# A change to a kernel

A Trainium2 kernel in raw Bass. Each change is traced through the code before it is run; then its result is given, and at the end why.

## The inputs

From the reference program:

~~~python
D_MODEL = 1024
BATCH = 1
SEQ = 512
DEPTH = 2
CHUNK = 64
Q_BLOCK = 128
N_HEADS = 8
QK_NOPE_DIM = 128
QK_ROPE_DIM = 64
V_HEAD_DIM = 128
Q_LORA_RANK = 512
KV_LORA_RANK = 256
ROPE_THETA = 10000.0
MAX_POS_OFFSET = 16384
CONV_WIDTH = 3
D_FF = ((8 * D_MODEL // 3 + 255) // 256) * 256
RMS_EPS = 1e-6
N_MLA_LAYERS = (DEPTH + 1) // 2
N_CONV_LAYERS = DEPTH // 2
MLA_IN_DIM = Q_LORA_RANK + KV_LORA_RANK + QK_ROPE_DIM
kernel_name = "hybrid_mla_shortconv_swiglu_trunk"
_drawn_inputs = setup_inputs
def setup_inputs(seed: int = 0) -> dict:
    key = jax.random.key(seed)
    ks = jax.random.split(key, 24)
    def w(k, shape, fan_in):
        return jax.random.normal(k, shape, jnp.float32) * (fan_in ** -0.5)
    def gain(k, shape):
        return 1.0 + 0.05 * jax.random.normal(k, shape, jnp.float32)
    x = jax.random.normal(ks[0], (BATCH, SEQ, D_MODEL), jnp.float32)
    offset = jax.random.randint(ks[1], (BATCH, 1), 0, MAX_POS_OFFSET, dtype=jnp.int32)
    positions = (offset + jnp.arange(SEQ, dtype=jnp.int32)[None, :]).astype(jnp.int32)
    L_a, L_b = N_MLA_LAYERS, N_CONV_LAYERS
    return {
        "x": x,
        "positions": positions,
        "mla_norm": gain(ks[2], (L_a, D_MODEL)),
        "mla_w_in": w(ks[3], (L_a, D_MODEL, MLA_IN_DIM), D_MODEL),
        "mla_g_cq": gain(ks[4], (L_a, Q_LORA_RANK)),
        "mla_g_ckv": gain(ks[5], (L_a, KV_LORA_RANK)),
        "mla_w_uq": w(ks[6], (L_a, Q_LORA_RANK, N_HEADS * (QK_NOPE_DIM + QK_ROPE_DIM)), Q_LORA_RANK),
        "mla_w_ukv": w(ks[7], (L_a, KV_LORA_RANK, N_HEADS * (QK_NOPE_DIM + V_HEAD_DIM)), KV_LORA_RANK),
        "mla_w_o": w(ks[8], (L_a, N_HEADS * V_HEAD_DIM, D_MODEL), N_HEADS * V_HEAD_DIM),
        "conv_norm": gain(ks[9], (L_b, D_MODEL)),
        "conv_w_in": w(ks[10], (L_b, D_MODEL, 3 * D_MODEL), D_MODEL),
        "conv_w": w(ks[11], (L_b, CONV_WIDTH, D_MODEL), CONV_WIDTH),
        "conv_w_out": w(ks[12], (L_b, D_MODEL, D_MODEL), D_MODEL),
        "ffn_norm": gain(ks[13], (DEPTH, D_MODEL)),
        "ffn_w_gate": w(ks[14], (DEPTH, D_MODEL, D_FF), D_MODEL),
        "ffn_w_up": w(ks[15], (DEPTH, D_MODEL, D_FF), D_MODEL),
        "ffn_w_down": w(ks[16], (DEPTH, D_FF, D_MODEL), D_FF),
        "final_norm": gain(ks[17], (D_MODEL,)),
    }
def setup_inputs(seed=0):
    import zlib
    import numpy as np
    out = dict(_drawn_inputs(seed))
    spreads = {}
    factors = {'mla_norm': 3.256,
     'mla_g_cq': 5.611,
     'mla_g_ckv': 3.639,
     'ffn_norm': 3.196,
     'conv_norm': 4.398}
    for name, (base, spread) in spreads.items():
        noise = np.random.default_rng([zlib.crc32(name.encode()), seed]).standard_normal(out[name].shape)
        drawn = base * np.exp(spread * noise) if base else spread * noise
        out[name] = __import__('jax').numpy.asarray(drawn.astype(out[name].dtype))
    for name, factor in factors.items():
        out[name] = (out[name] * factor).astype(out[name].dtype)
    return out
~~~

## The kernel

This version passes the check below. Parts that the changes do not touch are left out, as marked.

~~~python
from collections import Counter
from contextlib import ExitStack, contextmanager
import math
import numpy as np
import concourse.bass as bass
from concourse import mybir
F32 = mybir.dt.float32
F32R = mybir.dt.float32r
I32 = mybir.dt.int32
ALU = mybir.AluOpType
ACT = mybir.ActivationFunctionType
AX_X = mybir.AxisListType.X
ds = bass.ds
P = 128
SEQ = 512
TOK = SEQ // P
D = 1024
KD = D // P
HEADS, NOPE, ROPE, VDIM = 8, 128, 64, 128
QRANK, KVRANK = 512, 256
KQ, KKV = QRANK // P, KVRANK // P
D_FF = (8 * D // 3 + 255) // 256 * 256
KF = D_FF // P
CONV = 3
EPS = 1e-6
SCALE = 1.0 / math.sqrt(NOPE + ROPE)
HALF = ROPE // 2
SLOT = KD * 2 * P
PAIRS = HEADS // 2
DOWN_K = [range(0, 8), range(8, 16), range(16, KF)]
# ... lines 31 to 40 left out
FREQ, SIGN, HALF_PI, HEAD_MASK = N_VEC, N_VEC + 1, N_VEC + 2, N_VEC + 3
N_COLS = N_VEC + 5
# ... lines 43 to 52 left out
HT = SEQ // 2
BLOCK = K_PAIRS * P
X_B11, X_B12, X_B21, X_B22, X_T1, X_T2, X_T3, X_T4, X_FORMS = range(9)
X_PAIR = X_FORMS * HT
# ... lines 57 to 66 left out
CONV_AT = HEAD_OUT_AT = (INNER_AT, INNER_AT + KD * TILE_BYTES)
SIN_AT, SQ_AT, SOFTMAX_AT = (INNER_AT + (2 * KD + i) * TILE_BYTES for i in range(3))
ARENA = INNER_AT + KF * TILE_BYTES
PI_BELOW = 3.1415925
ROUND = 1.5 * 2.0 ** 23
FIRST_K = ((0, 1), (1, 2), (2, 3), (3, 5), (5, KD))
FIRST_N = 3 * P
FIRST_PIECES = [(int(k0 >= 5), (k0 - 5 * (k0 >= 5)) * FIRST_N, (k1 - 5 * (k0 >= 5)) * FIRST_N) for k0, k1 in FIRST_K]
WARM_UP = 13
MASKED = -float(2.0 ** 93)
Q_BANKS, K_BANKS, V_BANKS, TURNED, HEAD_BANKS = (4, 5, 6), (1, 2), (4, 5), ((7, 0, 7, 0), (7, 0, 6, 0)), (3, 7)
# ... lines 78 to 83 stand in the diff
    rest, parts = 2 * math.pi, []
    for _ in range(2):
        exponent = math.floor(math.log2(rest))
        unit = 2.0 ** (exponent - 11)
        parts.append(math.floor(rest / unit) * unit)
        rest -= parts[-1]
    return parts + [rest]
class Tally:
    def __init__(self):
        self.base, self.here, self.per, self.i = Counter(), Counter(), {}, None
    def add(self, name, k=1):
        self.here[name] += k
        return self.now(name)
# ... lines 97 to 101 left out
    def loop(self, engine, rounds, **per):
        self.base, self.here = self.base + self.here, Counter()
        with engine.Fori(0, rounds) as i:
            self.per, self.i = per, i
            yield i
            assert dict(+self.here) == per, (dict(self.here), per)
        self.base += Counter({k: v * rounds for k, v in per.items()})
        self.here, self.per, self.i = Counter(), {}, None
# ... lines 110 to 115 left out
def build(nc, x, head_in, positions, weights_in, out):
    with ExitStack() as ctx:
        def sb(name, cols, dt=F32):
            return ctx.enter_context(nc.sbuf_tensor(name, [P, cols], dt))
        def sem(name):
            return ctx.enter_context(nc.semaphore(name))
# ... lines 122 to 125 left out
        vec, xT = head[:, 0:N_COLS], head[:, N_COLS:N_COLS + KD * SEQ]
# ... lines 127 to 145 left out
        work = sb("work", 6 * SEQ)
        cos = sb("cos", SEQ)
        rstd = sb("rstd", SEQ)
        acc = sb("acc", SEQ)
        ident, ones = sb("ident", P), sb("ones", P)
        row_max, exp_bias, row_sum, row_inv = (placed(n, SOFTMAX_AT + 32 * i, 8, F32)
                                               for i, n in enumerate(("row_max", "exp_bias", "row_sum", "row_inv")))
        (token_rms, token_sum, x_scale, x_scale2, latent_sum, latent_rms, latent_scale, query_sum, query_scale) = (
            numbers[:, k * TOK:(k + 1) * TOK] for k in range(9))
        eps, act_scratch = numbers[:, 9 * TOK:9 * TOK + 1], numbers[:, 9 * TOK + 1:9 * TOK + 2]
        bank = [ctx.enter_context(nc.psum_tensor(f"bank{b}", [P, SEQ], F32)) for b in range(8)]
        A, MID, HEAD_OUT = (a_hi, a_lo), (mid_hi, mid_lo), (oo_hi, oo_lo)
        CONV_IN, INNER, X = (u_hi, u_lo), (inner_hi, inner_lo), (x_hi, x_lo)
        LATENT = tuple(t[:, CKV:CKV + KKV * SEQ] for t in HEAD_OUT)
        def tile(t, m, n=SEQ):
            return t[:, m * SEQ:m * SEQ + n]
        x_tokens = [work[:, j % 3 * D:(j % 3 + 1) * D] for j in range(TOK)]
        query_squares = [acc[:, :], sq[:, :], work[:, 3 * SEQ:4 * SEQ], work[:, 4 * SEQ:5 * SEQ]]
        def piece(t, i):
            s, c0, c1 = FIRST_PIECES[i]
# ... lines 166 to 171 stand in the diff
        copies = [[t[:, g * HT:(g + 1) * HT] for t in (work[:, 5 * SEQ:6 * SEQ], acc, cos)] for g in range(2)]
        def gate_half(m, half):
            return work[:, (3 + m) * SEQ + half * HT:(3 + m) * SEQ + (half + 1) * HT]
        def gain(name, m):
            return vec[:, ds(m + VEC[name], 1)] if not isinstance(m, int) else vec[:, VEC[name] + m:VEC[name] + m + 1]
        SWAPPED = ((slice(0, ROPE), slice(ROPE, P)), (slice(ROPE, P), slice(0, ROPE)))
        def tap(t, m):
            return vec[:, VEC["conv_w"] + t * KD + m:VEC["conv_w"] + t * KD + m + 1]
# ... lines 180 to 192 left out
        w_split = [sem(f"w_split{s}") for s in range(2)]
        piece_split[3], piece_split[4] = w_split
        chunk_done = [sem(f"chunk_done{s}") for s in range(2)]
        drained = [sem(f"drained{b}") for b in range(8)]
        operand_ready = sem("operand_ready")
# ... lines 198 to 201 left out
        squares_added = sem("squares_added")
        stat_summed = sem("stat_summed")
# ... lines 204 to 207 left out
        tile_summed = sem("tile_summed")
# ... lines 209 to 215 left out
        scores_done = sem("scores_done")
        max_ready = sem("max_ready")
        rotary_done = sem("rotary_done")
        first_query_done = sem("first_query_done")
        inverse_ready = sem("inverse_ready")
        probs_ready = sem("probs_ready")
# ... lines 222 to 228 stand in the diff
        formed = [sem(f"formed{s}") for s in range(2)]
        sums_hi = [sem(f"sums_hi{s}") for s in range(2)]
        sums_split = [sem(f"sums_split{s}") for s in range(2)]
        product_done = {n: sem(f"product{n}_done") for n in (1, 2, 3, 5, 6)}
        product_copied = sem("product_copied")
        x_scaled, x_formed, x_hi_made, x_split = sem("x_scaled"), sem("x_formed"), sem("x_hi_made"), sem("x_split")
        gate_scaled, result_added = sem("gate_scaled"), sem("result_added")
        inner_ready = sem("inner_ready")
        step = sem("step")
# ... lines 238 to 240 left out
        def _(sp):
# ... lines 242 to 245 left out
            def load(s, c, n=SLOT):
                wait(sp, w_split[s], T.add(f"slot{s}") - 1)
# ... lines 248 to 277 left out
            for j in range(TOK - 1):
                sp.wait_ge(left_ready, j + 1)
                sp.wait_ge(right_ready, j + 1)
                sp.dma_start(out[j * P:(j + 1) * P, :], xT[:, j * D:(j + 1) * D]).then_inc(out_stored, 16)
            for half, ready in ((1, right_ready), (0, left_ready)):
                sp.wait_ge(ready, TOK)
                sp.dma_start(out[(TOK - 1) * P:, half * SEQ:(half + 1) * SEQ], y_half(TOK - 1, half)).then_inc(out_stored, 16)
            sp.wait_ge(out_stored, 16 * (TOK + 1))
        @block.gpsimd
        def _(pool):
# ... lines 288 to 290 left out
            def do(instruction):
                instruction.then_inc(own, 1)
                n[0] += 1
                pool.wait_ge(own, n[0])
# ... lines 295 to 297 left out
            def add_query_squares(m):
# ... lines 299 to 301 left out
                pool.tensor_tensor(acc[:, :], acc[:, :], query_squares[m], ALU.add).then_inc(query_squares_added, 1)
# ... lines 303 to 327 left out
        def _(pe):
            T = Tally()
            def open_bank(b):
                wait(pe, drained[b], T.add(f"b{b}") - 1)
            def taken(b):
                pe.wait_ge(drained[b], T.now(f"b{b}"))
            def product(o, lhs, rhs, start, stop):
                pe.matmul(o, lhs[0], rhs[0], start=start, stop=False, skip_group_check=True)
                pe.matmul(o, lhs[0], rhs[1], start=False, stop=False, skip_group_check=True)
                return pe.matmul(o, lhs[1], rhs[0], start=False, stop=stop, skip_group_check=True)
            def slot(s, c0):
                return w_hi[s][:, c0:c0 + P], w_lo[s][:, c0:c0 + P]
            def operand(buf, k):
                if buf is X:
                    c = k // 2 * X_PAIR + k % 2 * SEQ
                    return x_hi[:, c:c + SEQ], x_lo[:, c:c + SEQ]
                return tile(buf[0], k), tile(buf[1], k)
            def chunk(s, banks, buf, ks=range(KD), first=True, last=True, ready=None, n0=0):
                pe.wait_ge(w_split[s], T.add(f"slot{s}"))
                if first:
                    for b in banks:
                        open_bank(b)
                k_tiles(s, banks, buf, ks, first, last, ready, n0).then_inc(chunk_done[s], 1)
            def k_tiles(s, banks, buf, ks, first, last, ready=None, n0=0):
                for n, k in enumerate(ks):
# ... lines 353 to 356 left out
                    for m, b in enumerate(banks):
                        mm = product(bank[b][:, :], slot(s, ((n0 + n) * len(banks) + m) * P), operand(buf, k),
                                     first and n == 0, last and n == len(ks) - 1)
                return mm
            def stat(b, tiles):
                if tiles:
                    pe.wait_ge(squares_added, T.add("added", tiles))
                open_bank(b)
                pe.matmul(bank[b][:, :], ones[:, :], acc[:, :], start=True, stop=True).then_inc(stat_summed, 1)
            def token_stat(b, squares):
                open_bank(b)
                for j in range(TOK):
                    mm = pe.matmul(bank[b][:, j:j + 1], squares[:, j * P:(j + 1) * P], ones[:, 0:1], start=True, stop=True)
                mm.then_inc(stat_summed, 1)
            def spread(b, diagonals):
                open_bank(b)
                for j in range(TOK):
                    pe.wait_ge(token_scales, T.add("scales"))
                    mm = pe.matmul(bank[b][:, j * P:(j + 1) * P], ones[:, :], diagonals[:, j * P:(j + 1) * P], start=True, stop=True)
# ... lines 376 to 384 left out
            for i, (k0, k1) in enumerate(FIRST_K):
                s, c0, _ = FIRST_PIECES[i]
                pe.wait_ge(piece_split[i], 1)
                mm = k_tiles(s, first_banks, A, range(k0, k1), k0 == 0, k1 == KD, 0, n0=c0 // FIRST_N)
# ... lines 389 to 406 left out
            made = KD
            def key(s, h):
                b = K_BANKS[h]
                open_bank(b)
                for k in range(KKV):
                    mm = product(bank[b][:, :], slot(s, (k * 4 + h) * P), operand(LATENT, k), k == 0, k == KKV - 1)
# ... lines 413 to 415 left out
            def query(s, m, latents=None):
                b = Q_BANKS[m]
                open_bank(b)
                for k in range(KQ):
                    if latents is not None:
                        pe.wait_ge(drained[latents[k][0]], latents[k][1])
                    mm = product(bank[b][:, :], slot(s, (k * 3 + m) * P), operand(A, k), k == 0, k == KQ - 1)
# ... lines 423 to 428 left out
            def values(s):
                for j in range(TOK):
# ... lines 431 to 433 left out
                    for k in range(KKV):
                        c = tuple(t[:, k * SEQ + j * P:k * SEQ + (j + 1) * P] for t in LATENT)
                        wv = tuple(t[:, (k * 4 + 2) * P:(k * 4 + 4) * P] for t in (w_hi[s], w_lo[s]))
                        mm = product(bank[b][:, j % 2 * 2 * VDIM:(j % 2 + 1) * 2 * VDIM], c, wv, k == 0, k == KKV - 1)
# ... lines 438 to 456 left out
            def turn(h, tiles):
                for qi in tiles:
# ... lines 459 to 461 left out
                    for j in range(qi + 1):
                        p0 = PROB[h][qi] + j * P
                        tr = pe.transpose(bank[b][:, j * P:(j + 1) * P], work[:, p0:p0 + P], ident[:, :])
                    tr.then_inc(probs_turned, 1)
                return [(TURNED[h][qi], T.now(f"b{TURNED[h][qi]}")) for qi in tiles]
            def heads(turned, values_taken):
                for b, n in values_taken:
                    pe.wait_ge(drained[b], n)
                for h, o in enumerate(HEAD_BANKS):
# ... lines 471 to 473 left out
                    for j in range(TOK):
                        v0, p0, n = VV + (j * 2 + h) * VDIM, PT[h] + j * SEQ, SEQ - j * P
                        mm = product(bank[o][:, j * P:], tuple(t[:, v0:v0 + VDIM] for t in MID),
# ... lines 477 to 493 left out
            with T.loop(pe, PAIRS - 1, slot0=1, slot1=1, rope=1, probs=8, **ROUND_USES):
                values_taken = [(b, T.now(f"b{b}")) for b in V_BANKS]
                scores()
                pe.wait_ge(w_split[0], T.add("slot0"))
# ... lines 498 to 503 left out
                pe.wait_ge(w_split[1], T.add("slot1"))
# ... lines 505 to 511 left out
            def output(s, m, ks):
# ... lines 513 to 515 left out
                for k in ks:
                    mm = product(bank[b][:, :], slot(s, (k * 2 + m) * P), operand(HEAD_OUT, k), k == 0, k == HEADS - 1)
                return mm
            early, half = range(HEADS - 2), (HEADS - 2) // 2
            pe.wait_ge(w_split[0], T.add("slot0"))
# ... lines 521 to 524 left out
            pe.wait_ge(w_split[1], T.add("slot1"))
# ... lines 526 to 535 left out
            output(0, 1, last_two).then_inc(chunk_done[0], 1)
            output(1, 1, early[half:])
            output(1, 0, last_two)
            output(1, 1, last_two).then_inc(chunk_done[1], 1)
            for s in range(2):
                chunk(s, W_O_BANKS[s], HEAD_OUT)
            def winograd(s, b0):
                p, q, r, t = b0, b0 + 1, b0 + 2, b0 + 3
                def block_product(b, weights, block, form, start):
                    for k in range(K_PAIRS):
                        c, n = block * BLOCK + k * P, k * X_PAIR + form * HT
                        mm = product(bank[b][:, 0:HT], tuple(w[:, c:c + P] for w in weights),
                                     tuple(x[:, n:n + HT] for x in X), start and k == 0, k == K_PAIRS - 1)
                    return mm
                blocks, block_sums = (block_hi[s], block_lo[s]), (s_hi[s], s_lo[s])
                pe.wait_ge(w_split[s], T.add(f"slot{s}"))
                for b in range(b0, b0 + 4):
                    open_bank(b)
                block_product(p, blocks, 1, X_B11, True).then_inc(product_done[1], 1)
                pe.wait_ge(sums_split[s], T.add(f"sums{s}"))
                block_product(q, block_sums, 0, X_T1, True).then_inc(product_done[5], 1)
                block_product(r, blocks, 2, X_B21, True).then_inc(product_done[2], 1)
                pe.wait_ge(product_copied, T.add("copied"))
                block_product(p, block_sums, 1, X_T2, False).then_inc(product_done[6], 1)
                pe.wait_ge(product_copied, T.add("copied"))
                block_product(q, block_sums, 2, X_B22, False).then_inc(product_done[3], 1)
# ... lines 562 to 568 stand in the diff
                pe.wait_ge(x_split, T.add("x", 2 * K_PAIRS))
                with T.loop(pe, KF // 2 - 1, slot0=1, slot1=1, sums0=1, sums1=1, copied=6,
# ... lines 571 to 589 stand in the diff
                chunk(c % 2, [2 * (c % 3), 2 * (c % 3) + 1], A, ready=made if c == 0 else None)
                if c == 0:
                    stat(6, KD)
            made += KD
            with T.loop(pe, 2, slot0=1, slot1=1, b0=1, b1=1, b2=1, b3=1):
# ... lines 595 to 617 stand in the diff
            def split(s, n=SLOT):
                k = T.add(f"slot{s}")
                act.wait_ge(raw_loaded[s], (k - 1) * 16)
                act.wait_ge(chunk_done[s], k - 1)
                act.activation(w_hi[s][:, 0:n], raw[s][:, 0:n], ACT.Copy).then_inc(hi_split[s], 1)
            def rms(b, width):
                act.wait_ge(stat_summed, T.add("stat"))
                act.activation(bank[b][:, :], bank[b][:, :], ACT.Sqrt, bias=eps[:, 0:1], scale=1.0 / width).then_inc(rms_done, 1)
            def token_rms_of(b, width):
                act.wait_ge(stat_summed, T.add("stat"))
                act.activation(token_rms[:, :], bank[b][:, 0:TOK], ACT.Sqrt, bias=eps[:, 0:1], scale=1.0 / width).then_inc(drained[b], 1)
            def take(dst, src, scale=1.0):
                act.activation(dst, src, ACT.Copy, scale=scale).then_inc(hi_taken, 1)
            def square(src, dst, ring):
                if ring:
                    wait(act, squares_added, max(0, T.add("added") - ring))
                act.activation(dst, src, ACT.Square).then_inc(squared, 1)
# ... lines 635 to 646 left out
            def idle_sqrt():
                act.activation(act_scratch[:, :], eps[:, :], ACT.Sqrt)
# ... lines 649 to 656 left out
            def token_squares(js):
                for j in js:
                    act.wait_ge(tokens_loaded[j], 16)
                    act.activation(x_tokens[j], x_tokens[j], ACT.Square, accum_out=token_sum[:, j:j + 1]).then_inc(tokens_squared, 1)
            token_squares(range(TOK - 1))
            act.wait_ge(chunk_done[1], 1)
            for b, squares in zip(LATENT_BANKS, (acc, sq)):
                act.activation(squares[:, :], bank[b][:, :], ACT.Square).then_inc(latent_squared, 1)
            token_squares([TOK - 1])
            act.wait_ge(tokens_squared, TOK)
            act.activation(token_rms[:, :], token_sum[:, :], ACT.Sqrt, bias=eps[:, 0:1], scale=1.0 / D).then_inc(rms_done, 1)
            act.wait_ge(drained[7], T.add("b7"))
            act.activation(latent_rms[:, :], latent_sum[:, :], ACT.Sqrt, bias=eps[:, 0:1], scale=1.0 / KVRANK).then_inc(rms_done, 1)
            split(1)
            act.wait_ge(rms_spread, 1)
            act.activation(sq[:, :], bank[7][:, :], ACT.Copy).then_inc(drained[7], 1)
            act.wait_ge(rms_spread, 2)
            act.activation(rstd[:, :], bank[0][:, :], ACT.Copy).then_inc(drained[0], 1)
            act.wait_ge(angles_ready, 1)
            act.activation(sin[:, :], cos[:, :], ACT.Sin, scale=vec[:, SIGN:SIGN + 1]).then_inc(trig_done, 1)
            act.activation(cos[:, :], cos[:, :], ACT.Abs).then_inc(trig_done, 1)
            act.wait_ge(trig_done, 2)
            act.activation(cos[:, :], cos[:, :], ACT.Sin, bias=vec[:, HALF_PI:HALF_PI + 1], scale=-1.0).then_inc(trig_done, 1)
            idle_sqrt()
            for t, b in enumerate(LATENT_BANKS):
                act.wait_ge(drained[b], T.add(f"b{b}"))
# ... lines 683 to 697 left out
            for h in range(2):
                act.activation(tile(a_lo, KQ + KKV + h), tile(work, 2), ACT.Copy,
                               scale=vec[:, HEAD_MASK + h:HEAD_MASK + h + 1]).then_inc(key_ready, 1)
# ... lines 701 to 708 left out
            def queries(s):
                for h in range(2):
                    if h == 0:
                        act.wait_ge(first_query_done, T.add("query"))
                    else:
                        act.wait_ge(chunk_done[s], T.now(f"slot{s}"))
                    take(tile(mid_hi[:, QN:], h), bank[Q_BANKS[h]][:, :])
            def values(s):
                act.wait_ge(chunk_done[s], T.now(f"slot{s}"))
                for h, b in enumerate(V_BANKS):
                    take(tile(mid_hi[:, VV:], h), bank[b][:, :])
            def exps(h):
                for qi in range(TOK):
                    act.wait_ge(max_ready, T.add("max"))
                    k, L = h * TOK + qi, (qi + 1) * P
                    act.activation(work[:, PROB[h][qi]:PROB[h][qi] + L], bank[qi][:, 0:L], ACT.Exp, bias=exp_bias[:, k:k + 1],
                                   scale=query_scale[:, qi:qi + 1], accum_out=row_sum[:, k:k + 1]).then_inc(drained[qi], 1)
            def normalised(h):
                for qi in range(TOK):
                    act.wait_ge(inverse_ready, T.add("inverse"))
                    k, pr = h * TOK + qi, work[:, PROB[h][qi]:PROB[h][qi] + (qi + 1) * P]
                    act.activation(pr, pr, ACT.Copy, scale=row_inv[:, k:k + 1]).then_inc(probs_ready, 1)
# ... lines 731 to 743 left out
            act.wait_ge(drained[7], T.add("b7"))
            act.activation(token_rms[:, :], query_sum[:, :], ACT.Sqrt, bias=eps[:, 0:1], scale=1.0 / QRANK).then_inc(rms_done, 1)
# ... lines 746 to 770 left out
            banks_used(dict(b0=6, b1=2, b2=2, b3=3, b6=1, b7=4))
            def residuals(banks, per, sizes, last=False, norm=None):
                chunks = KD // 2 * per
                for c in range(chunks):
                    pair, s = c // per, c % 2
                    if norm:
                        x_operands(pair, banks[pair % len(banks)], norm, lambda: split(s, sizes[0]))
# ... lines 778 to 785 stand in the diff
            def x_operands(k, banks, norm, split_next):
                buf, half = x_form[k % 2], X_PAIR // 2
                def part_hi(n):
                    cols = slice(k * X_PAIR + n * half, k * X_PAIR + (n + 1) * half)
                    act.activation(x_hi[:, cols], buf[:, n * half:(n + 1) * half], ACT.Copy).then_inc(x_hi_made, 1)
                if k < K_PAIRS - 1:
# ... lines 792 to 794 left out
                for h, b in enumerate(banks):
                    act.wait_ge(drained[b], T.add(f"b{b}"))
                    act.activation(tile(buf, h), tile(xT, 2 * k + h), ACT.Copy, scale=gain(norm, 2 * k + h)).then_inc(x_scaled, 1)
                act.wait_ge(x_scaled, T.add("scaled", 2))
                part_hi(0)
                for h in range(2):
                    square(tile(xT, 2 * k + h), tile(work, 4 + h), 2)
# ... lines 802 to 807 left out
            def silu(m):
                act.wait_ge(gate_scaled, T.add("gated"))
                act.activation(tile(work, 3 + m), tile(work, 3 + m), ACT.Silu).then_inc(silu_done, 1)
            def blocks_hi(s):
                k = T.add(f"slot{s}")
                act.wait_ge(formed[s], T.add(f"formed{s}"))
                act.wait_ge(chunk_done[s], k - 1)
# ... lines 815 to 817 left out
            def copy(g, n):
                b = (GATE_BANK, UP_BANK)[g] + (n == 5)
                act.wait_ge(product_done[n], T.add(f"p{n}"))
                act.activation(copies[g][(1, 5, 6).index(n)], bank[b][:, 0:HT], ACT.Copy).then_inc(product_copied, 1)
            def copy_last(g):
                b = (GATE_BANK, UP_BANK)[g]
                act.wait_ge(drained[b + 2], T.add(f"b{b + 2}"))
                act.wait_ge(chunk_done[g], T.now(f"slot{g}"))
                act.activation(copies[g][0], bank[b][:, 0:HT], ACT.Copy).then_inc(drained[b], 1)
                T.add(f"b{b}")
            def inner_his(ms, ready):
                for m in ms:
                    if m > 1:
                        act.wait_ge(inner_ready, ready + m - 1)
# ... lines 832 to 853 left out
            def ffn(layer):
                idle_sqrt()
                rms(4, D)
                blocks_hi(0)
                sums_hi_of(0)
                act.wait_ge(drained[1], T.add("b1"))
                for m in range(2):
                    act.activation(tile(work, 3 + m), tile(work, 3 + m), ACT.Silu).then_inc(silu_done, 1)
                banks_used(dict(b0=1, b2=1, b3=1, b4=1))
                rest = KF // 2 - 1
                gate(copy_first=True)
                up()
                with T.loop(act, rest - 2, slot0=1, slot1=1, formed0=1, formed1=1, p1=2, p5=2, p6=2, gated=2, b0=1, b2=1, b4=1, b6=1):
                    gate()
                    up()
                gate()
                split(0)
                copy(1, 1)
                copy(1, 5)
                silu(0)
                silu(1)
                ready = layer * (KF - 2)
                inner_his(range(2), ready)
                copy(1, 6)
                inner_his(range(2, HELD), ready)
                copy_last(1)
                inner_his(range(HELD, 12), ready)
                split(1)
                inner_his(range(12, KF), ready)
                banks_used({f"b{b}": rest for g in (GATE_BANK, UP_BANK) for b in (g + 1, g + 3)})
                residuals(DOWN_BANKS, 3, DOWN_AHEAD, layer == 1)
            residuals(W_O_BANKS, 1, [SLOT], norm="ffn_norm0")
            ffn(0)
            for c in range(12):
                if c % 3 == 2:
                    for b in range(2):
                        act.wait_ge(drained[4 + b], T.add(f"b{4 + b}"))
                        act.activation(tile(work, 2 + b), tile(work, 4 + b), ACT.Copy,
                                       scale=tap(CONV - 1, c // 3 * 2 + b)).then_inc(taps_started, 1)
                split(c % 2)
                if c == 0:
                    rms(6, D)
# ... lines 896 to 906 stand in the diff
            def do(instruction):
                instruction.then_inc(step, 1)
                T.add("step")
            def settle():
                v.wait_ge(step, T.now("step"))
            def drain(b, instruction):
                instruction.then_inc(drained[b], 1)
                T.add(f"b{b}")
            def ready(instruction):
                instruction.then_inc(operand_ready, 1)
                T.add("operand")
            def all_ready():
                v.wait_ge(operand_ready, T.now("operand"))
            def landed(*banks):
                for b in banks:
                    v.wait_ge(drained[b], T.now(f"b{b}"))
            def done(s):
                v.wait_ge(chunk_done[s], T.now(f"slot{s}"))
            def split(s, n=SLOT):
                v.wait_ge(hi_split[s], T.add(f"slot{s}") - 1)
                v.tensor_tensor(w_lo[s][:, 0:n], raw[s][:, 0:n], w_hi[s][:, 0:n], ALU.subtract).then_inc(w_split[s], 1)
# ... lines 928 to 936 left out
            def clear_acc():
                wait(v, squares_added, T.now("added"))
                do(v.memset(acc[:, :], 0.0))
                settle()
            def add_squares(buffers):
                for buf in buffers:
                    wait(v, squares_added, T.now("added"))
                    v.wait_ge(squared, T.add("squared"))
                    T.add("added")
                    v.tensor_tensor(acc[:, :], acc[:, :], buf, ALU.add).then_inc(squares_added, 1)
            def inverse_rms(b):
                v.wait_ge(rms_done, T.add("rms"))
                drain(b, v.reciprocal(rstd[:, :], bank[b][:, :]))
                landed(b)
            def scaled(m, b):
                drain(b, v.tensor_tensor(tile(work, m), bank[b][:, :], rstd[:, :], ALU.mult))
# ... lines 953 to 956 left out
            def rotate(dst, tmp, src, b=None):
                do(v.tensor_tensor(dst, src, cos[:, :], ALU.mult))
                for to, of in SWAPPED:
                    part = v.tensor_tensor(tmp[to, :], src[of, :], sin[of, :], ALU.mult)
                    if to.start and b is not None:
                        drain(b, part)
# ... lines 963 to 968 left out
            def diagonals(dst, scale):
                for j in range(TOK):
                    v.tensor_scalar(dst[:, j * P:(j + 1) * P], ident[:, :], scale[:, j:j + 1], None, ALU.mult).then_inc(token_scales, 1)
# ... lines 972 to 975 left out
            v.memset(ones[:, :], 1.0).then_inc(ones_made, 1)
# ... lines 977 to 1143 left out
            def added():
                v.wait_ge(result_added, T.now("result"))
            def next_operands(ms, name):
                added()
                if name:
                    normed(name, ms)
                add_squares([tile(work, 4), tile(work, 5)])
            def x_forms(k):
                buf = x_form[k % 2]
# ... lines 1153 to 1160 left out
            def x_rest_of(k, n):
                half = X_PAIR // 2
# ... lines 1163 to 1165 left out
            def mixer_out(all_banks):
                for c in range(K_PAIRS):
                    banks = all_banks[c % 2]
# ... lines 1169 to 1218 left out
            def top_right(g, dst):
# ... lines 1220 to 1222 left out
                drain(b, v.tensor_tensor(dst(0, 1), bank[b][:, 0:HT], copies[g][2], ALU.add))
            def bottom(g, dst):
                done(g)
                b = (GATE_BANK, UP_BANK)[g]
                v.wait_ge(drained[b], T.add(f"b{b}"))
                do(v.tensor_tensor(dst(1, 1), copies[g][0], copies[g][1], ALU.add))
                drain(b + 3, v.tensor_tensor(dst(1, 0), bank[b + 3][:, 0:HT], copies[g][0], ALU.add))
            def inner_product(f, m, banks):
# ... lines 1231 to 1233 left out
                v.tensor_tensor(t, t, tile(work, 3 + m), ALU.mult).then_inc(inner_ready, 1)
# ... lines 1235 to 1271 left out
            def ffn(name):
                plain_round()
                with T.loop(v, KF // 2 - 2, slot0=1, slot1=1, sums0=1, sums1=1, copied=6, p2=2, p3=2, silu=2,
                            inner=2, step=8, b0=1, b1=1, b2=1, b3=1, b4=1, b5=1, b6=1, b7=1) as i:
                    winograd_round(i * 2 + 2)
                winograd_round(KF - 2, last=True)
                clear_acc()
                inner_rests(range(HELD, 12))
                split(1)
                inner_rests(range(12, KF))
                def weigh(ms):
                    for m in ms:
                        v.tensor_scalar(final_x(m), tile(xT, m), gain("final_norm", m), None, ALU.mult).then_inc(weighted, 1)
                def down_round(m, last):
                    for c in range(6):
                        if c % 3 == 2:
                            pair = c // 3
                            banks, ms = DOWN_BANKS[pair], [m + (2 * pair + k) for k in range(2)]
                            v.wait_ge(tile_summed, T.add("summed"))
                            add_scaled(banks[0], ms[0])
                            if last and pair == 1:
# ... lines 1293 to 1306 stand in the diff
                            v.wait_ge(w_split[c % 2], T.now(f"slot{c % 2}"))
                        if last and c == 2:
                            weigh(range(KD // 2))
                        if last and c == 3:
                            weigh(range(KD // 2, KD - 2))
                if name:
                    with T.loop(v, 2, slot0=3, slot1=3, summed=2, result=4, b4=1, b5=1, b6=1, b7=1, step=4, squared=4, added=4, operand=4) as i:
                        down_round(i * 4, False)
                else:
                    down_round(0, False)
                    down_round(4, True)
            clear_acc()
            mixer_out(W_O_BANKS)
            ffn("conv_norm")
            for c in range(12):
# ... lines 1322 to 1332 left out
                if part == 1:
# ... lines 1334 to 1336 left out
                    settle()
                if part < 2:
                    continue
                for b in range(2):
                    drain(4 + b, v.tensor_tensor(u[b], bank[4 + b][:, :], y[b], ALU.mult))
                landed(0, 1, 4, 5)
                for b in range(2):
                    v.wait_ge(taps_started, m + b + 1)
                    do(v.scalar_tensor_tensor(y[b][:, 1:], u[b][:, 0:SEQ - 1], tap(CONV - 2, m + b), y[b][:, 1:], ALU.mult, ALU.add))
                settle()
                for b in range(2):
                    do(v.scalar_tensor_tensor(y[b][:, 2:], u[b][:, 0:SEQ - 2], tap(CONV - 3, m + b), y[b][:, 2:], ALU.mult, ALU.add))
                settle()
                for b in range(2):
                    do(v.tensor_tensor(B[b], B[b], y[b], ALU.mult))
                settle()
                inner_operands(m, 0)
# ... lines 1354 to 1365 stand in the diff
    a = chunk.reshape(P, K_PAIRS, 2, 2, P)
    return np.concatenate([a[:, :, k, m].reshape(P, -1) for k, m in ((0, 1), (0, 0), (1, 0), (1, 1))], axis=1)
def weight_stream(w):
    def span(c0, n=2 * P):
        return list(range(c0, c0 + n))
    w_in, uq, ukv = w["mla_w_in"][0], w["mla_w_uq"][0], w["mla_w_ukv"][0]
    rotary = QRANK + KVRANK
    first = columns(w_in, span(QRANK) + span(rotary, HALF) * 2 + span(rotary + HALF, HALF) * 2)
    yield first[:, :5 * FIRST_N]
    yield first[:, 5 * FIRST_N:]
    yield columns(w_in, span(0))
    yield columns(w_in, span(2 * P))
    def pair(weight, h, parts):
        return columns(weight, [c for at, n in parts for g in (h, h + 1) for c in span(g * sum(n for _, n in parts) + at, n)])
    queries = [pair(uq, h, ((0, NOPE), (NOPE, HALF), (NOPE + HALF, HALF))) for h in range(0, HEADS, 2)]
    latents = [pair(ukv, h, ((0, NOPE), (NOPE, VDIM))) for h in range(0, HEADS, 2)]
# ... lines 1382 to 1385 left out
    for layer in range(2):
# ... lines 1387 to 1392 left out
        for f in range(KF // 2):
            for part in ("ffn_w_gate", "ffn_w_up"):
                chunk = columns(w[part][layer], span(f * 2 * P))
# ... lines 1396 to 1399 left out
def kernel(**inputs):
# ... lines 1401 to 1403 left out
    chunks = list(weight_stream(w))
    weights = np.zeros((len(chunks), P, SLOT), np.float32)
    for c, chunk in enumerate(chunks):
# ... lines 1407 to 1424 left out
    result = run_bass_kernel_spmd(nc, [arrays], core_ids=[0])
    return result.results[0]["out"][None]
~~~

## The check

Each version is built for the chip and then run in the instruction-level simulator with its race detector on. The run must end, and the outputs must be finite and agree with the reference within bounds. A version can fail by a data race, a semaphore race, a deadlock, NaN or inf, wrong values, a read of memory that it has not written, or a refusal by the build. The simulator fills memory that was never written with NaN and refuses most reads of bytes that still belong to an earlier tile. The race detector takes semaphore waits and drains, with what follows from them, as order. Queue order serves between TensorE's matmuls and transposes, except in the row-tile case below; on another engine it does not order a compute instruction's write after an earlier compute instruction's read, whatever the distance. It also counts as data races, when nothing orders them, two engines on one PSUM bank and 32-partition quadrant, reads included; two matmuls from different row tiles of one tiling mode into one bank and quadrant; and two Pool instructions in which different Q7 cores both read or both write the same 16 partitions, the cores being counted from each operand's start partition. A wait on an engine's compute instruction covers its earlier compute instructions. Most reads of SBUF or PSUM bytes last written under another tensor's name are refused, padding included.

## Change 1, to the kernel above

~~~diff
--- before.py
+++ after.py
@@ -78,6 +78,7 @@
 LATENT_BANKS, KEY_BANK, CQ_BANKS = (4, 5), 6, (1, 2, 0, 3)
 W_O_BANKS, DOWN_BANKS, CONV_OUT_BANKS = ((4, 5), (2, 6)), ((4, 5), (6, 7)), ((0, 1), (2, 3))
 GATE_BANK, UP_BANK = 4, 0
+LEFT_BANKS, HALF_BANKS = (4, 5, 7, 6), (7, 3)
 ROUND_USES = dict(b0=6, b1=3, b2=3, b3=3, b4=2, b5=2, b6=2, b7=4)
 PROB = [[h * 1280 + x for x in (0, 128, 384, 768)] for h in range(2)]
 def two_pi_parts():
@@ -166,6 +167,8 @@
             return t[s][:, c0:c1]
         def final_x(m):
             return raw[m // TOK][:, m % TOK * SEQ:(m % TOK + 1) * SEQ]
+        def half_of(t, h):
+            return t[:, h * HT:(h + 1) * HT]
         def y_half(j, half):
             return xT[:, j * D + half * SEQ:j * D + (half + 1) * SEQ]
         sums = work[:, 0:3 * BLOCK]
@@ -222,7 +225,8 @@
         probs_turned = sem("probs_turned")
         head_done = sem("head_done")
         weighted = sem("weighted")
-        tokens_turned = sem("tokens_turned")
+        half_summed, half_squared = sem("half_summed"), sem("half_squared")
+        right_turned, left_turned = sem("right_turned"), sem("left_turned")
         token_scaled = sem("token_scaled")
         left_ready, right_ready = sem("left_ready"), sem("right_ready")
         out_stored = sem("out_stored")
@@ -562,7 +566,32 @@
                 block_product(t, blocks, 3, X_T4, True)
                 pe.wait_ge(product_copied, T.add("copied"))
                 block_product(p, blocks, 0, X_T3, False).then_inc(chunk_done[s], 1)
-            def ffn(made):
+            def last_pair(c):
+                s, ks, b = c % 2, DOWN_K[c % 3], DOWN_BANKS[1][0]
+                pe.wait_ge(w_split[s], T.add(f"slot{s}"))
+                if c == 3:
+                    for bank_used in (b, *HALF_BANKS):
+                        open_bank(bank_used)
+                def whole(n, k):
+                    return product(bank[b][:, :], slot(s, n * 2 * P), operand(INNER, k), k == 0, k == KF - 1)
+                def half(h, n, k):
+                    return product(bank[HALF_BANKS[h]][:, 0:HT], slot(s, (n * 2 + 1) * P),
+                                   tuple(half_of(t, h) for t in operand(INNER, k)), k == 0, k == KF - 1)
+                if c < 5:
+                    for n, k in enumerate(ks):
+                        whole(n, k)
+                        half(0, n, k)
+                        mm = half(1, n, k)
+                    mm.then_inc(chunk_done[s], 1)
+                    return
+                for n, k in enumerate(ks):
+                    mm = whole(n, k)
+                mm.then_inc(tile_summed, 1)
+                for h in range(2):
+                    for n, k in enumerate(ks):
+                        mm = half(h, n, k)
+                    mm.then_inc((half_summed, chunk_done[s])[h], 1)
+            def ffn(made, last=False):
                 chunk(0, [0, 1], X, ready=T.now("x"))
                 stat(4, KD)
                 chunk(1, [2, 3], X)
@@ -571,19 +600,29 @@
                             b0=1, b1=1, b2=1, b3=1, b4=1, b5=1, b6=1, b7=1):
                     winograd(0, GATE_BANK)
                     winograd(1, UP_BANK)
-                with T.loop(pe, 2, slot0=3, slot1=3, b4=1, b5=1, b6=1, b7=1):
+                def down_chunk(c):
+                    banks, ks = DOWN_BANKS[c // 3], DOWN_K[c % 3]
+                    if c % 3 < 2:
+                        chunk(c % 2, banks, INNER, ks, c % 3 == 0, False, ready=made if c < 3 else None)
+                    else:
+                        pe.wait_ge(w_split[c % 2], T.add(f"slot{c % 2}"))
+                        for m, b in enumerate(banks):
+                            for n, k in enumerate(ks):
+                                if c < 3 and m == 0:
+                                    pe.wait_ge(operand_ready, made + k + 1)
+                                mm = product(bank[b][:, :], slot(c % 2, (n * 2 + m) * P), operand(INNER, k), False, k == KF - 1)
+                            mm.then_inc((tile_summed, chunk_done[c % 2])[m], 1)
+                if last:
                     for c in range(6):
-                        banks, ks = DOWN_BANKS[c // 3], DOWN_K[c % 3]
-                        if c % 3 < 2:
-                            chunk(c % 2, banks, INNER, ks, c % 3 == 0, False, ready=made if c < 3 else None)
-                        else:
-                            pe.wait_ge(w_split[c % 2], T.add(f"slot{c % 2}"))
-                            for m, b in enumerate(banks):
-                                for n, k in enumerate(ks):
-                                    if c < 3 and m == 0:
-                                        pe.wait_ge(operand_ready, made + k + 1)
-                                    mm = product(bank[b][:, :], slot(c % 2, (n * 2 + m) * P), operand(INNER, k), False, k == KF - 1)
-                                mm.then_inc((tile_summed, chunk_done[c % 2])[m], 1)
+                        down_chunk(c)
+                    for c in range(3):
+                        down_chunk(c)
+                    for c in range(3, 6):
+                        last_pair(c)
+                else:
+                    with T.loop(pe, 2, slot0=3, slot1=3, b4=1, b5=1, b6=1, b7=1):
+                        for c in range(6):
+                            down_chunk(c)
                 return made + KF
             made = ffn(made)
             for c in range(12):
@@ -595,23 +634,41 @@
                 for s in range(2):
                     chunk(s, CONV_OUT_BANKS[s], CONV_IN, ready=made)
             made += KD
-            made = ffn(made)
-            for j in range(TOK):
-                open_bank(j)
-            for m in range(KD // 2, KD):
-                pe.wait_ge(weighted, m + 1)
-                for j in range(TOK):
-                    c = (m - KD // 2) * P
-                    tr = pe.transpose(bank[j][:, c:c + P], final_x(m)[:, j * P:(j + 1) * P], ident[:, :])
-                    if m == KD - 1:
-                        tr.then_inc(tokens_turned, 1)
-            pe.wait_ge(squares_added, T.add("added", KD))
-            token_stat(7, acc)
-            for j in range(TOK):
-                open_bank(TOK + j)
+            made = ffn(made, last=True)
+            def token_sums(h):
+                pe.wait_ge(half_squared, h + 1)
+                for j in range(2 * h, 2 * h + 2):
+                    for squares, first in ((acc, True), (tile(work, 5), False)):
+                        mm = pe.matmul(bank[6][:, j:j + 1], squares[:, j * P:(j + 1) * P], ones[:, 0:1], start=first, stop=not first,
+                                       skip_group_check=True)
+                mm.then_inc(stat_summed, 1)
+            def turn_right(h):
+                for j in range(2 * h, 2 * h + 2):
+                    open_bank(j)
+                for m in range(KD // 2, KD):
+                    pe.wait_ge(weighted, m + 1 + (h if m == KD - 1 else 0))
+                    for j in range(2 * h, 2 * h + 2):
+                        c = (m - KD // 2) * P
+                        tr = pe.transpose(bank[j][:, c:c + P], final_x(m)[:, j * P:(j + 1) * P], ident[:, :])
+                        if m == KD - 1:
+                            tr.then_inc(right_turned, 1)
+            def turn_left(j):
+                b = LEFT_BANKS[j]
+                open_bank(b)
                 for m in range(KD // 2):
-                    tr = pe.transpose(bank[TOK + j][:, m * P:(m + 1) * P], final_x(m)[:, j * P:(j + 1) * P], ident[:, :])
-                tr.then_inc(tokens_turned, 1)
+                    tr = pe.transpose(bank[b][:, m * P:(m + 1) * P], final_x(m)[:, j * P:(j + 1) * P], ident[:, :])
+                tr.then_inc(left_turned, 1)
+            pe.wait_ge(squares_added, T.add("added", KD - 1))
+            open_bank(6)
+            token_sums(0)
+            turn_right(0)
+            turn_left(0)
+            token_sums(1)
+            T.add("b6")
+            turn_left(1)
+            turn_right(1)
+            turn_left(2)
+            turn_left(3)
         @block.scalar
         def _(act):
             T = Tally()
@@ -778,8 +835,12 @@
                         continue
                     if not last or c < chunks - 2:
                         split(s, sizes[c % len(sizes)])
+                    if last and c == chunks // 2:
+                        idle_sqrt()
                     if c % per == per - 1:
                         for h, b in enumerate(banks[pair % len(banks)]):
+                            if last and c == chunks - 1 and h == 1:
+                                break
                             act.wait_ge(result_added, T.add("result"))
                             T.add(f"b{b}")
                             square(tile(xT, 2 * pair + h), tile(work, 4 + h), 2)
@@ -896,11 +957,28 @@
             banks_used(dict(b0=4, b1=4, b2=4, b3=4, b6=1))
             residuals(CONV_OUT_BANKS, 1, [SLOT], norm="ffn_norm1")
             ffn(1)
-            token_rms_of(7, D)
-            act.wait_ge(token_scaled, 1)
-            for j in range(TOK):
-                act.wait_ge(tokens_turned, j + 1)
+            T.add("b7")
+            def half_square(h):
+                act.wait_ge(result_added, T.add("result"))
+                if h == 0:
+                    act.wait_ge(squares_added, T.add("added") - 2)
+                act.activation(half_of(tile(work, 5), h), half_of(tile(xT, KD - 1), h), ACT.Square).then_inc(half_squared, 1)
+            def half_rms(h):
+                act.wait_ge(stat_summed, T.add("stat"))
+                act.activation(token_rms[:, 2 * h:2 * h + 2], bank[6][:, 2 * h:2 * h + 2], ACT.Sqrt, bias=eps[:, 0:1],
+                               scale=1.0 / D).then_inc(drained[6], 1)
+            def right(j):
+                act.wait_ge(token_scaled, j // 2 + 1)
+                act.wait_ge(right_turned, j + 1)
                 act.activation(y_half(j, 1), bank[j][:, :], ACT.Copy, scale=query_scale[:, j:j + 1]).then_inc(right_ready, 1)
+            half_square(0)
+            half_rms(0)
+            half_square(1)
+            right(0)
+            half_rms(1)
+            right(1)
+            right(2)
+            right(3)
         @block.vector
         def _(v):
             T = Tally()
@@ -1293,14 +1371,11 @@
                                 added()
                                 weigh([ms[0]])
                                 add_squares([tile(work, 4)])
+                            if last and pair == 1:
+                                continue
                             done(c % 2)
                             add_scaled(banks[1], ms[1])
-                            if last and pair == 1:
-                                added()
-                                weigh([ms[1]])
-                                add_squares([tile(work, 5)])
-                            else:
-                                next_operands(ms, name)
+                            next_operands(ms, name)
                         if not (last and c >= 4):
                             split(c % 2, DOWN_AHEAD[c])
                         if last and c in (2, 3):
@@ -1354,12 +1429,38 @@
                 split(c % 2)
             mixer_out(CONV_OUT_BANKS)
             ffn(None)
-            v.wait_ge(drained[7], T.add("b7"))
-            v.reciprocal(query_scale[:, :], token_rms[:, :]).then_inc(token_scaled, 1)
-            v.wait_ge(token_scaled, 1)
-            for j in range(TOK):
-                v.wait_ge(tokens_turned, TOK + j + 1)
-                v.tensor_scalar(y_half(j, 0), bank[TOK + j][:, :], query_scale[:, j:j + 1], None, ALU.mult).then_inc(left_ready, 1)
+            def half_result(h):
+                t, x_last = (half_of(tile(buf, m), h) for buf, m in ((work, 1), (xT, KD - 1)))
+                if h == 0:
+                    v.wait_ge(half_summed, 1)
+                else:
+                    done(1)
+                b = HALF_BANKS[h]
+                drain(b, v.tensor_tensor(t, bank[b][:, 0:HT], half_of(rstd, h), ALU.mult))
+                landed(b)
+                v.tensor_tensor(x_last, t, x_last, ALU.add).then_inc(result_added, 1)
+                T.add("result")
+            def half_weighed(h):
+                added()
+                v.tensor_scalar(half_of(final_x(KD - 1), h), half_of(tile(xT, KD - 1), h), gain("final_norm", KD - 1), None,
+                                ALU.mult).then_inc(weighted, 1)
+            def token_scale(h):
+                v.wait_ge(drained[6], T.add("b6"))
+                v.reciprocal(query_scale[:, 2 * h:2 * h + 2], token_rms[:, 2 * h:2 * h + 2]).then_inc(token_scaled, 1)
+            def left(j):
+                v.wait_ge(token_scaled, j // 2 + 1)
+                v.wait_ge(left_turned, j + 1)
+                v.tensor_scalar(y_half(j, 0), bank[LEFT_BANKS[j]][:, :], query_scale[:, j:j + 1], None, ALU.mult).then_inc(left_ready, 1)
+            half_result(0)
+            half_weighed(0)
+            half_result(1)
+            token_scale(0)
+            half_weighed(1)
+            left(0)
+            token_scale(1)
+            left(1)
+            left(2)
+            left(3)
 def columns(w, cols):
     return w.reshape(-1, P, w.shape[1])[:, :, cols].transpose(1, 0, 2).reshape(P, -1)
 def block_order(chunk):
~~~

### Trace

1. The diff, hunk by hunk.
- Constants: `LEFT_BANKS = (4, 5, 7, 6)`, `HALF_BANKS = (7, 3)`.
- `half_of` cuts 256 columns.
- Semaphores: `half_summed`, `half_squared`, `right_turned`, `left_turned` replace `tokens_turned`.
- PE `last_pair`: tile 6 in bank 6, tile 7 in two halves in banks 7 and 3; `down_chunk` is factored out, and the last FFN is unrolled.
- PE tail: `token_sums` in bank 6, `turn_right` in banks 0-3, `turn_left` in banks 4, 5, 7, 6.
- ACT `residuals`: an extra `idle_sqrt`, and a `break` before tile 7.
- ACT tail: `half_square` into work tile 5, `half_rms` from bank 6, `right`.
- V `down_round`: `continue` after tile 6.
- V tail: `half_result`, `half_weighed`, `token_scale`, `left`.

2. `last_pair` products. KF = 22 and `DOWN_K` is 0-7, 8-15, 16-21. For c = 3 (slot 1), n = 0, k = 0, `whole` starts bank 6 with weight columns 0:128, and `half` starts banks 7 and 3 with columns 128:256. For c = 4 (slot 0), k = 8..15 accumulates. For c = 5, k = 16..21 is last. The weight offsets equal `(n * 2 + m) * P`. The three groups lie in three banks. Could one start clear another's bits? The Trainium skill's PSUM page limits the clear to the one 2 KiB bank, so no. All INNER tiles were waited for at c < 3.

3. Signals of c = 5: `tile_summed` after bank 6, `half_summed` after bank 7, `chunk_done[1]` after bank 3. Each bank's last matmul carries its increment. V reads bank 6 while PE writes 7, then bank 7 while PE writes 3, so no bank is shared. Chunks 3 and 4 increment `chunk_done[1]` and `chunk_done[0]`, so each chunk still counts once.

4. Unrolled `down_chunk`: the six chunks and then three chunks plus `last_pair` give slot0 = slot1 = 3 per round, as the loop declared. Banks 4 to 7 are opened once per round. Bank 3 is opened once more, at c = 3. Its previous use is the winograd round, drained by V in `drain(b + 3, ...)`, and `open_bank(3)` waits for that.

5. V's `continue` at c = 5. It skips `done`, `add_scaled(banks[1], ...)`, `next_operands(ms, name)` and the later `if`s. At c = 5 none of the printed later `if`s acts: the split needs c < 4, the `w_split` wait c in (2, 3), the weighs c = 2 or 3. The lost `done(1)` returns in `half_result(1)`; V's last `split(1)` was at c = 3, for chunk 5, so `T.now("slot1")` is chunk 5's number. Closed.

6. `half_result`. Half 0 waits `half_summed >= 1`, reads bank 7 columns 0:256, multiplies by `rstd` 0:256, drains 7, waits with `landed(7)`, then adds into xT tile 7. Half 1 does so with bank 3. V's loop declares b3=1 and b7=1, so it tracks both counts. The body of `add_scaled` is left out; tile 5's and tile 6's additions are covered by `added()` before work tile 1 is rewritten. Each instruction has at most one PSUM input, which is legal on VectorE.

7. `result_added` counts. Take R before the last FFN's down rounds. Tiles 0-6 give R+7 and the halves R+8 and R+9. ACT breaks before tile 7, having counted R+7; `half_square(0)` and `(1)` wait R+8 and R+9. Equal on both sides.

8. Work tile 5. Does `half_square(0)` overwrite tile 5's squares before V adds them? With A as the earlier count, tiles 0-6 take ACT to A+7; `T.add("added") - 2` is A+6, and V's sixth addition is tile 5. The wait covers it. The second half writes other columns.

9. PE's `squares_added` wait: A+7, and V ends at A+7 because tile 7 never enters `acc`. `token_sums` adds work tile 5 to `acc` per token group, so all eight tiles are summed. h = 0 uses j = 0, 1, columns 0:256, exactly the half signalled by `half_squared >= 1`; h = 1 uses 256:512 after 2.

10. Accumulation in bank 6. For j = 0, `start` writes column 0 and the second matmul adds. For j = 1, `start` clears the bank's bits, but column 0 is finished and its data stays. Columns 2 and 3 go likewise.

11. Bank 6 as a conflict: does `token_sums(1)` write while `half_rms(0)` reads? PE first waits `half_squared >= 2`. That increment is on `half_square(1)`, after `half_rms(0)` on ACT, and a wait on an engine's compute instruction covers its earlier compute instructions. Closed.

12. `drained[6]`, with n after V's tile 6: PE `open_bank(6)` waits n; `half_rms(0)` makes n+1, `half_rms(1)` n+2. V's `token_scale` waits n+1 and n+2. PE adds one by `T.add("b6")`, and `turn_left(3)` waits n+2. Without that extra add the wait would have been one short; it is present. The increments are chained by PE's `open_bank(6)` wait for n and by step 11, so none can be exchanged for another.

13. Other banks: 0, 1, 2 wait for the winograd drains; 3 and 7 for `half_result`; 4 and 5 for the first pair's drains. After `right_turned` 1, PE continues in bank 1 while ACT reads bank 0. The turned banks are not written again.

14. `weighted`: tiles 0-3 give 4, 4-5 give 6, tile 6 gives 7, the halves 8 and 9. `turn_right(0)` ends on 8 and reads final tile 7 columns 0:256; `turn_right(1)` ends on 9 and reads 256:512. `turn_left` reads tiles 0-3, which 8 already covers. `raw[1]` was freed by V's `w_split` wait at c = 3.

15. Deadlock? ACT's `right(0)` sits before `half_rms(1)`. It needs `token_scaled` 1, from `half_rms(0)`, and `right_turned` 1, which needs weighted 8, from `half_weighed(0)`. V's `token_scale(0)` follows `half_result(1)`, which only needs PE's matmuls already issued. V's `left(0)` precedes `token_scale(1)` and needs `turn_left(0)`, which PE issues before waiting on `half_squared` 2. PE's `turn_right(1)` needs weighted 9, from V before `left(0)`. `turn_left(3)` needs `half_rms(1)`, whose inputs are `token_sums(1)` and a finished `right(0)`. No cycle.

16. Overwriting xT. `right(0)` writes tile 1: `token_scaled` covers V's weigh, and ACT's own square was covered when V waited `squared`. `right(3)` writes tile 7: `right_turned` 4 follows PE's waits on weighted 9 and `half_squared` 2, so both of ACT's reads and V's weigh are finished. `left(3)` writes tile 6 after `left_turned` 4, which follows weighted 7; ACT's square of tile 6 was waited for by `add_squares`.

17. Scales: `token_rms` and `query_scale` are written in disjoint pairs of columns; token j waits `token_scaled >= j // 2 + 1`, on V as well as ACT. SP's `left_ready` and `right_ready` still reach j + 1 in order.

18. `idle_sqrt` writes only `act_scratch`, which no printed line reads. Between it and its predecessor ACT waits on V results that follow later ACT increments, so the writes are ordered. There are three more semaphores in all. The new operands are 256-column slices, a width the winograd products already give the PE.

19. Forecast: every count and bank handover closes. The riskiest new access is the second `token_sums` into bank 6 beside ACT's read, closed by `pe.wait_ge(half_squared, h + 1)`. The remaining doubt is the unseen body of `add_scaled` and V's bank 3 count in left-out lines. The version is expected to pass.

Verdict before the run: it passes the check (chance of passing: 88 in 100).

### Result

The version passed the check. It also gave the right result on a Trainium2 chip.

## Why change 1 passed

A near version failed with a data race:

~~~text
PsumBankConflict: PSUM bank conflict (core 0): DVE READ(bank7) and the earlier PE WRITE(bank7) both use PSUM bank 7, partitions 0-31, and nothing orders them: the earlier instruction is PE instruction #6442 and engine DVE is only synchronized with PE instructions through #6424.
Prior Instruction I-3723 :  PE Matmult out=[dt.float32@bank7_set+256:[[512, 128], [1, 256]]] in=[dt.float32r@inner_hi_59_set+11008:[[11264, 128], [1, 256]], dt.float32r@split1_set+3464:[[4104, 128], [1, 128]]] start_tensor_calc=False stop_tensor_calc=True tile_size=(128, 128) tile_position=(0, 0)  update:S[chunk_done1]++1
[cut]
~~~

From that version to this one (the hunks that bear on the fault; one other is left out):

~~~diff
--- before.py
+++ after.py
@@ -79,5 +79,5 @@
 W_O_BANKS, DOWN_BANKS, CONV_OUT_BANKS = ((4, 5), (2, 6)), ((4, 5), (6, 7)), ((0, 1), (2, 3))
 GATE_BANK, UP_BANK = 4, 0
-LEFT_BANKS = (4, 5, 7, 6)
+LEFT_BANKS, HALF_BANKS = (4, 5, 7, 6), (7, 3)
 ROUND_USES = dict(b0=6, b1=3, b2=3, b3=3, b4=2, b5=2, b6=2, b7=4)
 PROB = [[h * 1280 + x for x in (0, 128, 384, 768)] for h in range(2)]
@@ -567,14 +567,29 @@
                 pe.wait_ge(product_copied, T.add("copied"))
                 block_product(p, blocks, 0, X_T3, False).then_inc(chunk_done[s], 1)
-            def last_chunk(banks, ks):
-                pe.wait_ge(w_split[1], T.add("slot1"))
+            def last_pair(c):
+                s, ks, b = c % 2, DOWN_K[c % 3], DOWN_BANKS[1][0]
+                pe.wait_ge(w_split[s], T.add(f"slot{s}"))
+                if c == 3:
+                    for bank_used in (b, *HALF_BANKS):
+                        open_bank(bank_used)
+                def whole(n, k):
+                    return product(bank[b][:, :], slot(s, n * 2 * P), operand(INNER, k), k == 0, k == KF - 1)
+                def half(h, n, k):
+                    return product(bank[HALF_BANKS[h]][:, 0:HT], slot(s, (n * 2 + 1) * P),
+                                   tuple(half_of(t, h) for t in operand(INNER, k)), k == 0, k == KF - 1)
+                if c < 5:
+                    for n, k in enumerate(ks):
+                        whole(n, k)
+                        half(0, n, k)
+                        mm = half(1, n, k)
+                    mm.then_inc(chunk_done[s], 1)
+                    return
                 for n, k in enumerate(ks):
-                    mm = product(bank[banks[0]][:, :], slot(1, n * 2 * P), operand(INNER, k), False, k == KF - 1)
+                    mm = whole(n, k)
                 mm.then_inc(tile_summed, 1)
                 for h in range(2):
                     for n, k in enumerate(ks):
-                        mm = product(half_of(bank[banks[1]], h), slot(1, (n * 2 + 1) * P),
-                                     tuple(half_of(t, h) for t in operand(INNER, k)), False, k == KF - 1)
-                    mm.then_inc((half_summed, chunk_done[1])[h], 1)
+                        mm = half(h, n, k)
+                    mm.then_inc((half_summed, chunk_done[s])[h], 1)
             def ffn(made, last=False):
                 chunk(0, [0, 1], X, ready=T.now("x"))
@@ -1420,6 +1436,7 @@
                 else:
                     done(1)
-                do(v.tensor_tensor(t, half_of(bank[DOWN_BANKS[1][1]], h), half_of(rstd, h), ALU.mult))
-                settle()
+                b = HALF_BANKS[h]
+                drain(b, v.tensor_tensor(t, bank[b][:, 0:HT], half_of(rstd, h), ALU.mult))
+                landed(b)
                 v.tensor_tensor(x_last, t, x_last, ALU.add).then_inc(result_added, 1)
                 T.add("result")
~~~

The riskiest place is the final chunk, where VectorE takes the first half of tile 7 while TensorE still computes the second half. `mm.then_inc((half_summed, chunk_done[s])[h], 1)` releases VectorE after half 0 alone. This is safe because `half` writes `bank[HALF_BANKS[h]][:, 0:HT]` with `HALF_BANKS` = `(7, 3)`: VectorE reads bank 7 while TensorE is in bank 3. `open_bank` at c = 3 and `drain(b, ...)` with `landed(b)` cover both handovers.

The near version kept both halves in `half_of(bank[banks[1]], h)`, columns of bank 7. Its message shows the result: the matmul at `bank7_set+256`, carrying `chunk_done1`, is PE #6442, and DVE is synchronized only through #6424. The gap of 18 is six k tiles of three matmuls, exactly half 1. So #6424 is likely the matmul that raised `half_summed`.

Disjoint columns do not help. The rule, in the check and in the Trainium skill's PSUM page, is that two engines may not use one bank and 32-partition quadrant unordered. On a chip the page gives `PSUM_COLLISION` and wrong data; no chip run of the near version is shown.

The trace in hindsight. The forecast was right. Step 3 decided it: each half's last matmul carries its own increment, and VectorE reads bank 7 while TensorE writes bank 3. Steps 11 and 12 close the other shared bank, bank 6, with `half_squared` 2 and the extra `T.add("b6")`; the counts n, n+1, n+2 recount correctly. Step 6 rested partly on the left-out body of `add_scaled`, and step 18 names none of the waits around `idle_sqrt` and does not form the semaphore total. The pass settles step 19's doubt about `add_scaled` and VectorE's bank 3 count, and the chip run gave the right result.

To carry over. When a change releases a reader after half of a matmul output while TensorE still computes the other half, check that the halves lie in different PSUM banks, since disjoint columns of one bank still conflict. Then check that each new bank is opened and drained on the count of every engine that later waits for it.
